# A change to a kernel

A Trainium2 kernel in raw Bass. Each change is traced through the code before it is run; then its result is given, and at the end why.

## The inputs

From the reference program:

~~~python
D_MODEL = 1024
BATCH = 1
SEQ = 512
DEPTH = 1
DEC_BATCH = 1
DEC_SEQ = 32
PAST_LEN = 512
CHUNK = 64
HEAD_DIM = 64
A_HEADS = 8
A_KV = 2
A_GROUP = A_HEADS // A_KV
WINDOW = 128
WIN_CHUNKS = WINDOW // CHUNK
BAND = (WIN_CHUNKS + 1) * CHUNK
B_HEADS = 8
B_KV = 2
B_GROUP = B_HEADS // B_KV
IDX_HEADS = 8
IDX_DIM = 64
TOPK_MAX = 256
Q_BLOCK = 128
N_BUCKETS = 32
MAX_DIST = 128
PLE_DIM = 256
N_GROUPS = 4
EXP_PER_GROUP = 8
N_EXPERTS = N_GROUPS * EXP_PER_GROUP
TOP_K_IN_GROUP = 2
D_EXPERT = 512
MOE_BLOCK = 128
EPS = 1e-6
ATTN_SCALE = HEAD_DIM ** -0.5
IDX_SCALE = IDX_DIM ** -0.5
IDX_HEAD_SCALE = IDX_HEADS ** -0.5
A_Q_W = A_HEADS * HEAD_DIM
A_KV_W = A_KV * HEAD_DIM
B_Q_W = B_HEADS * HEAD_DIM
B_KV_W = B_KV * HEAD_DIM
IDX_Q_W = IDX_HEADS * IDX_DIM
IN_WIDTHS = (A_Q_W, A_KV_W, A_KV_W, B_Q_W, B_KV_W, B_KV_W, IDX_Q_W, IDX_DIM, IDX_HEADS, D_MODEL, D_MODEL)
IN_SPLITS = tuple(int(v) for v in np.cumsum(IN_WIDTHS)[:-1])
IN_W = int(sum(IN_WIDTHS))
~~~

The reference program's inputs, by name, type and shape:

~~~text
x_prompt: float32 [1, 512, 1024]
x_sample: float32 [1, 32, 1024]
cache_win_k: float32 [1, 1, 128, 2, 64]
cache_win_v: float32 [1, 1, 128, 2, 64]
cache_k: float32 [1, 1, 512, 2, 64]
cache_v: float32 [1, 1, 512, 2, 64]
cache_idx_k: float32 [1, 1, 512, 64]
p_prompt: float32 [1, 1, 512, 256]
p_sample: float32 [1, 1, 32, 256]
rel_bias: float32 [32, 16]
g_attn: float32 [1, 1024]
w_in: float32 [1, 1024, 4168]
attn_sink: float32 [1, 8]
w_branch_a: float32 [1, 512, 1024]
w_branch_b: float32 [1, 512, 1024]
w_out: float32 [1, 1024, 1024]
g_ffn: float32 [1, 1024]
w_group: float32 [1, 1024, 4]
b_group: float32 [1, 4]
w_router: float32 [1, 1024, 32]
b_router: float32 [1, 32]
w_up: float32 [1, 32, 1024, 512]
w_gate: float32 [1, 32, 1024, 512]
w_down: float32 [1, 32, 512, 1024]
g_ple: float32 [1, 1024]
w_ple_gate: float32 [1, 1024, 1024]
w_ple: float32 [1, 256, 1024]
g_final: float32 [1024]
~~~

## The kernel

This version passes the check below. Parts that the changes do not touch are left out, as marked.

~~~python
from contextlib import ExitStack
import math
import numpy as np
import concourse.bass as bass
from concourse import mybir
F32 = mybir.dt.float32
BF16 = mybir.dt.bfloat16
F32R = mybir.dt.float32r
I32 = mybir.dt.int32
U32 = mybir.dt.uint32
ALU = mybir.AluOpType
ACT = mybir.ActivationFunctionType
AX = mybir.AxisListType.X
P = 128
D = 1024
KD = D // P
NP = 512
NS = 32
NT = NP + NS
HALF = NT // 2
TILES = 5
ROWS = [P, P, P, P, NS]
PAD = TILES * P
PAST = 512
CHUNK = 64
HD = 64
HEADS = 8
KV = 2
HG = HEADS // KV
WIN = 128
TOPK_P = min(256, NP // 4)
TOPK_S = min(256, (PAST + NS) // 4)
BUCKETS, MAX_DIST = 32, 128
DIST = 384
# ... lines 35 to 40 left out
QW = 256
CHUNKS = 2 * D // QW
# ... lines 43 to 46 left out
IW_SCALE = HEADS ** -0.5 * HD ** -0.5
BLK = 64
MAIN = EXPERTS * BLK
OVER = 2 * NT // BLK
# ... lines 51 to 61 left out
IKW = HD + HEADS
# ... lines 63 to 66 left out
OUTPUTS = [('y_prompt', (1, NP, D)), ('y_sample', (1, NS, D)),
           ('new_win_k_prompt', (1, 1, WIN, KV, HD)), ('new_win_v_prompt', (1, 1, WIN, KV, HD)),
           ('new_k_prompt', (1, 1, NP, KV, HD)), ('new_v_prompt', (1, 1, NP, KV, HD)),
           ('new_idx_k_prompt', (1, 1, NP, HD)),
           ('new_win_k_sample', (1, 1, NS, KV, HD)), ('new_win_v_sample', (1, 1, NS, KV, HD)),
           ('new_k_sample', (1, 1, NS, KV, HD)), ('new_v_sample', (1, 1, NS, KV, HD)),
           ('new_idx_k_sample', (1, 1, NS, HD))]
def bucket_columns():
    rel = np.arange(DIST) - DIST0
# ... lines 76 to 83 left out
class Use:
    def __init__(self, slot, fill, by, out, before):
        self.slot, self.fill, self.by, self.out, self.before = slot, fill, by, out, before
def ring(uses, slots):
    said, done, order = {}, {}, []
    for n, (name, by) in enumerate(uses):
        done[by] = done.get(by, 0) + 1
        before = (order[n - slots].by, order[n - slots].out) if n >= slots else None
# ... lines 92 to 96 left out
WIDE, WIDE_DONE = ring(
    [(('xT', t), 'dve') for t in range(TILES)] + [(('iq', m), 'act') for m in range(4)]
    + [(('ikT', s), 'dve') for s in 'ps']
    + [(('dots', b, h), 'act') for b in BLOCKS for h in range(HEADS)]
    + [(('kbT', s), 'act') for s in 'ps'] + [(('kaT', s), 'act') for s in 'ps']
    + [(('qb', m), 'act') for m in range(4)] + [(('qa', m), 'act') for m in range(4)], 3)
NARROW, NARROW_DONE = ring(
    [('table', 'dve')] + [(('ikw', t), 'dve') for t in range(TILES)]
    + [(('kvb', t), 'act') for t in range(TILES)] + [(('kva', t), 'act') for t in range(TILES)], 2)
UNITS, GROUP_OF, GROUP_UNITS, SET_OF, SET_LAST = [], [], [], [], []
for _br in 'ab':
    for _b in [0, 1, 2, 3, 's']:
        GROUP_UNITS.append([])
        for _j in range(KV if _b == 's' else HEADS):
# ... lines 111 to 126 left out
def unit_keys(br, b):
    if b == 's':
        return WIN + NS if br == 'a' else PAST + NS
# ... lines 130 to 149 left out
def _program(nc, A, ctx):
    free_from = [(nc.sbuf_base + 31) // 32 * 32]
    twins = {}
    def twin(v, stage, lo, hi):
        t = nc.alloc_sbuf_tensor_at(name=f"{v.name}_{stage}_{lo}", shape=[P, hi - lo], dtype=F32R,
                                    offset=address[v.name] + 4 * lo)
        twins.setdefault((v.name, stage), []).append((lo, hi, t))
# ... lines 157 to 162 left out
    def rounded(v, stage="merge"):
        at = v.offset - v.offset // v.ap[0][0] * v.ap[0][0]
        for lo, hi, t in twins[(v.tensor.name, stage)]:
            if lo <= at < hi:
                return bass.AP(tensor=t, offset=v.offset // v.ap[0][0] * (hi - lo) + at - lo,
                               ap=[[hi - lo, v.ap[0][1]]] + [list(x) for x in v.ap[1:]])
    def sem(name):
        return ctx.enter_context(nc.semaphore(name))
    x_nat = sb("x_nat", [P, TILES, D])
    hT = sb("hT", [P, KD, PAD])
    xf = sb("xf", [P, TILES, D])
    g_fin = sb("g_fin", [P, D])
    ident = sb("ident", [P, P])
    identb = sb("identb", [P, P], BF16)
    before = sb("before", [P, P], BF16)
    onesb = sb("onesb", [P, P], BF16)
    gains = sb("gains", [P, 3, KD])
    w_rt = sb("w_rt", [P, KD, GROUPS + EXPERTS])
    b_rt = sb("b_rt", [P, GROUPS + EXPERTS])
    nrm = sb("nrm", [P, 44])
    sink_in = sb("sink_in", [P, HEADS])
    stat = sb("stat", [P, 4, 10, HEADS])
    wts = sb("wts", [P, TILES, 2])
    over_i = sb("over_i", [1, OVER + 1], I32)
    arena = sb("arena", [P, 35700])
    assert free_from[0] <= nc.sbuf_usable_end
# ... lines 189 to 197 stand in the diff
    def at(kb, dims, dt=F32):
        n = int(np.prod(dims)) * (2 if dt == BF16 else 4) // 4
        lo = int(kb * 256)
        assert lo + n <= 35700
        v = arena[:, lo:lo + n]
        v = v.bitcast(dt) if dt != F32 else v
        names = "abcd"[:len(dims)]
        if len(dims) == 1:
            return v
        return v.rearrange(f"p ({' '.join(names)}) -> p {' '.join(names)}",
                           **{k: d for k, d in zip(names[1:], dims[1:])})
    slab = [at(0, [KD, 512]), at(16, [KD, 512])]
    slab_ikw = at(16, [KD, IKW])
    slab_kvb = at(24, [KD, 256])
    slab_kva = at(16, [KD, 256])
    toep = at(32.5, [3, 16, TW], BF16)
    toep_s = at(56.5, [3, 4, WIN + NS], BF16)
    kaT = at(61, [NP + WIN + NS])
    kbT = at(64, [NP + PAST + NS])
    ikT = at(68.5, [NP + PAST + NS])
# ... lines 218 to 234 stand in the diff
    score_s = xf[:, :, :].rearrange("p t n -> p (t n)")[:, KD * NT:KD * NT + PAST + NS]
    def block_score(b):
        if b == 's':
            return NS, PAST + NS, score_s[0:NS, :]
        return P, P * (b + 1), score[:, BLOCKS.index(b), 0:P * (b + 1)]
    kv_hi = {'b': at(32.5, [KD, 256]), 'a': at(40.5, [KD, 256])}
    def plane(h):
        return 2 * (h % HG) + h // HG
    def q_hi(dst, m, k):
# ... lines 244 to 251 left out
    cb_v = kv[:, 4008:4520].rearrange("p (t n) -> p t n", t=4)
    ci_k = kv[:, 4520:5032].rearrange("p (t r n) -> p t r n", t=4, r=2)
    xff = xf[:, :, :].rearrange("p t n -> p (t n)")
    oT = [at(24, [4, NT]), at(88.5, [4, NT])]
    c_gate = [at(0, [KD, QW]), at(32.5, [KD, QW])]
    c_br = [at(8, [4, QW]), at(40.5, [4, QW])]
    c_gate_hi = [at(12, [KD, QW]), at(44.5, [KD, QW])]
    c_br_hi = [at(20, [4, QW]), at(52.5, [4, QW])]
    oT_hi = [at(80, [4, NT]), at(56.5, [4, NT])]
    mT = at(97.25, [KD, NT])
# ... lines 262 to 270 stand in the diff
        n = int(np.prod(dims)) * (2 if dt == BF16 else 4) // 4
        first = rt_at.get(lo, int(lo * 256))
# ... lines 273 to 279 stand in the diff
    pick = stat[:, :, :, :].rearrange("p a b c -> p (a b c)").rearrange("p (t k e) -> p t k e", t=TILES, k=2)
    gather_of, scatter_of = rt(keep, [PAIRS + OVER]).bitcast(U32), rt(keep, [COLS]).bitcast(U32)
    gather_now, scatter_now = rt(keep, [1]).bitcast(U32), rt(keep, [1]).bitcast(U32)
    rt_place, rt_mark, rt_pos = rt(keep, [BLK]), rt(keep, [TILES, 2]), rt(keep, [TILES, 2])
    rt_ge, rt_e21, rt_sum = rt(keep, [TILES, GROUPS]), rt(keep, [TILES, 1]), rt(keep, [TILES, 1])
    rt_lg = rt(work, [TILES, 8 + GROUPS + EXPERTS])
    rt_top, rt_gm = rt(work, [TILES, 16]), rt(work, [TILES, 8])
    rt_el, rt_t1, rt_t2 = rt(work, [EXPERTS + 8]), rt(work, [EXPERTS + 8]), rt(work, [EXPERTS + 8])
    rt_free, rt_pen = rt(work, [8 + GROUPS]), rt(work, [GROUPS])
    place_hot = rt(work, [2, 2, BLK])
    rt_thr, rt_step, rt_cnt = rt(work, [PER]), rt(work, [OVER]), rt(work, [EXPERTS])
    rt_cmp = rt(work, [EXPERTS, PER])
    rt_over = rt(work, [1])
# ... lines 293 to 299 stand in the diff
    hid = [xm[:, 0:256], xm[:, 256:512]]
    hidT = [xm[:, 512 + 256 * s:768 + 256 * s].rearrange("p (c t) -> p c t", c=2) for s in range(2)]
    ye = [xm[:, 1024:1536], xm[:, 1536:2048]]
    ot_at = [D]
    def over_rt(dims):
        n = int(np.prod(dims))
        v = xff[:, ot_at[0]:ot_at[0] + n]
        ot_at[0] += n
        assert ot_at[0] <= 3 * D
        names = "ab"[:len(dims)]
        return v if len(dims) == 1 else v.rearrange("p (a b) -> p a b", a=dims[0])
    ot_place, ot_prod = over_rt([2 * TILES, BLK]), over_rt([2 * TILES, EXPERTS])
    ot_col, ot_mark = over_rt([2 * TILES, OVER]), over_rt([2 * TILES])
    ot_nov, ot_end, ot_d, ot_zero = (over_rt([EXPERTS]) for _ in range(4))
    ot_si, ot_at_col, ot_row, ot_sel = over_rt([2 * TILES]).bitcast(I32), over_rt([2 * TILES]), over_rt([2 * TILES]), over_rt([2 * TILES])
    ot_ti = over_rt([OVER]).bitcast(I32)
# ... lines 316 to 330 stand in the diff
        return ps[:, 2 * slot:2 * slot + 2, :].rearrange("p b n -> p (b n)")
    def scores_at(u):
        first = score_banks(u)[0]
        return ps[:, first:first + 2, :].rearrange("p b n -> p (b n)") if first < 3 else ps[:, 3, :]
    def by_half(v):
        return v.rearrange("p (a n) -> p a n", a=2)
    def banks(w, lo=0, hi=P):
        return w[lo:hi].rearrange("p (a n) -> p a n", a=2)[:, :, 0:HALF]
    ys = nc.dram_tensor("expert_rows", [4 * NT, D // 2], F32, kind="Internal").ap()
    xn_d = nc.dram_tensor("normed_rows", [NT, D], F32, kind="Internal").ap()
    toep_d = nc.dram_tensor("toeplitz", [3, 16, P, DIST], BF16, kind="Internal").ap()
# ... lines 342 to 344 left out
    slab_in = {n: sem(f"slab_in_{n}") for n in ['iq', 'ikw', 'kvb', 'qb', 'kva', 'qa']}
# ... lines 346 to 349 left out
    f_high, f_split, sw_high, sw_split = (sem(n) for n in ["f_high", "f_split", "sw_high", "sw_split"])
    wide_full, wide_out = sem("wide_full"), {'dve': sem("wide_out_dve"), 'act': sem("wide_out_act")}
    narrow_full, narrow_out = sem("narrow_full"), {'dve': sem("narrow_out_dve"), 'act': sem("narrow_out_act")}
# ... lines 353 to 355 left out
    tabp_ready = sem("tabp_ready")
# ... lines 357 to 369 left out
    late_full, late_out = sem("late_full"), {'dve': sem("late_out_dve"), 'act': sem("late_out_act")}
# ... lines 371 to 400 left out
    def _(sp):
# ... lines 402 to 406 left out
        for n, g in enumerate(['g_attn', 'g_ffn', 'g_ple']):
            load(gains[:, n, :], A[g][0].rearrange("(p c) -> p c", c=KD), gains_in)
        load(onehot[0:BUCKETS, :], A['bucket_of_distance'], table_in)
        load(relb[0:BUCKETS, :], A['rel_bias'], table_in)
        load(slab[0], w_in[:, :, C_IQ:C_IQ + 512], slab_in['iq'])
        load(slab_ikw, w_in[:, :, C_IK:C_IK + IKW], slab_in['ikw'])
        load(slab_kvb, w_in[:, :, C_KVB:C_KVB + 256], slab_in['kvb'])
# ... lines 414 to 425 left out
        load(g_fin[:, :], A['g_final'].unsqueeze(0).to_broadcast([P, D]), consts_in)
        load(sink_in[:, :], A['attn_sink'].to_broadcast([P, HEADS]), consts_in)
        sp.wait_ge(tabp_ready, 1)
        for r in range(3):
            load(toep_d[r], tabp[0:16, r, :].unsqueeze(1).to_broadcast([16, P, DIST]), toep_out)
        sp.wait_ge(wide_full, WIDE[('iq', 3)].fill)
        load(slab[0], w_in[:, :, C_QB:C_QB + 512], slab_in['qb'])
        sp.wait_ge(wide_full, WIDE[('ikT', 'p')].fill)
        load(slab_kva, w_in[:, :, C_KVA:C_KVA + 256], slab_in['kva'])
        sp.wait_ge(narrow_full, NARROW[('kva', 4)].fill)
        load(slab[1], w_in[:, :, C_QA:C_QA + 512], slab_in['qa'])
        sp.wait_ge(toep_out, 48)
        load(toep, bass.AP(tensor=toep_d.tensor, offset=toep_d[0].offset + P,
                           ap=[[DIST - 1, P], [16 * P * DIST, 3], [P * DIST, 16], [1, TW]]), toep_in)
        for hh in range(HG):
            for r in range(3):
                load(toep_s[32 * hh:32 * hh + NS, r],
                     bass.AP(tensor=toep_d.tensor, offset=toep_d[0].offset + (16 * r + hh) * P * DIST + P,
                             ap=[[DIST - 1, NS], [HG * P * DIST, 4], [1, WIN + NS]]), toep_in)
        def load_chunk(q):
            k, col = q % 2, q % 4 * QW
            load(c_gate[k], w_in[:, :, (C_GA, C_GB)[q // 4] + col:(C_GA, C_GB)[q // 4] + col + QW], chunk_in[k])
            for g in range(KV):
                load(c_br[k][g * HD:(g + 1) * HD], A[('w_branch_a', 'w_branch_b')[q // 4]][0].rearrange(
                    "(g h d) n -> g d h n", g=KV, h=HG)[g][:, :, col:col + QW], chunk_in[k])
        sp.wait_ge(wide_full, WIDE[('qa', 3)].fill)
# ... lines 452 to 454 left out
        for k in range(4):
            load(w_o[k], A['w_out'][0].rearrange("(c p) n -> p c n", p=P)[:, :, k * QW:(k + 1) * QW], w_o_in)
# ... lines 457 to 459 left out
        for q in range(2, CHUNKS):
            sp.wait_ge(late_full, LATE[('b' + 'ab'[(q - 2) // 4], (q - 2) % 4 * 2 + 1)].fill)
# ... lines 462 to 465 left out
        def load_dn(k, e):
            parts = len(w_dn[k])
            for h in range(parts):
                load(w_dn[k][h], A['w_down'][0, bass.ds(e, 1)].rearrange("e (h c p) n -> h p (e c) n", h=parts, p=P)[h], dn_in[k])
        sp.wait_ge(late_full, LATE[('bb', 7)].fill)
# ... lines 471 to 475 left out
        for e in range(1, PLACES):
            for n, m in enumerate(('w_gate', 'w_up')):
# ... lines 478 to 498 left out
        with sp.If(n_over > 0):
            sp.wait_ge(ov['table'], 2)
            with sp.Fori(0, n_over) as k:
# ... lines 502 to 505 left out
                load(w_dn[0][0], A['w_down'][0, bass.ds(e, 1)].rearrange("e (c p) n -> p (e c) n", p=P), ov['in'])
        sp.wait_ge(ov['free'], n_over + 1)
        load(w_pl, A['w_ple'][0].rearrange("(c p) n -> p c n", p=P), w_pl_in)
        for s in range(2):
            sp.wait_ge(ye_stored[s], 16 * PAIRS)
        for t in range(TILES):
            load(yg[t][0:ROWS[t]], ys.rearrange("(t k h) n -> t k (h n)", k=2, h=2)[tok(t)], gathered[t])
# ... lines 513 to 519 left out
    def _(pool):
        n = [0]
        def link(ins):
            n[0] += 1
            ins.then_inc(pool_step, 1)
            pool.wait_ge(pool_step, n[0])
        link(pool.memset(ident[:, :], 0.0))
        link(pool.affine_select(out=ident[:, :], in_=ident[:, :], compare_op=ALU.not_equal, fill=1.0, base=0,
                                pattern=[[-1, P]], channel_multiplier=1))
        link(pool.memset(onesb[:, :], 1.0))
# ... lines 530 to 554 stand in the diff
                low(s[:, 0:4, m * P:(m + 1) * P], q_hi(dst, m, 0), "front")
                low(s[:, 4:8, m * P:(m + 1) * P], q_hi(dst, m, 1), "front").then_inc(sw_split, 1)
        query_weights_low(3, slab[0], qb)
        pool.wait_ge(narrow_out['act'], NARROW[('kvb', 4)].out)
        for nm, c in (('new_k', 0), ('new_v', P)):
            store(A[nm + '_prompt'][0, 0].rearrange("(t s) k d -> s t (k d)", s=P), kv_b[:, 0:4, c:c + P])
            store(A[nm + '_sample'][0, 0].rearrange("s k d -> s (k d)"), kv_b[0:NS, 4, c:c + P])
        pool.wait_ge(narrow_out['act'], NARROW[('kva', 4)].out)
        for nm, c in (('new_win_k', 0), ('new_win_v', P)):
            store(A[nm + '_prompt'][0, 0].rearrange("s k d -> s (k d)"), kv_a[:, 3, c:c + P])
            store(A[nm + '_sample'][0, 0].rearrange("s k d -> s (k d)"), kv_a[0:NS, 4, c:c + P])
        query_weights_low(7, slab[1], qx)
        pool.wait_ge(sw_split, 10)
        for q, dst in (('qb', qb), ('qa', qx)):
            for m in range(4):
                pool.wait_ge(wide_full, WIDE[(q, m)].fill)
# ... lines 571 to 574 left out
        for k in range(8):
            pool.wait_ge(o_high, k + 1)
            low(oT[k // 4][:, k % 4, :], oT_hi[k // 4][:, k % 4, :]).then_inc(o_split, 1)
# ... lines 578 to 593 left out
        token_bound, row_bound = pool.to_reg(NT - 1), pool.to_reg(4 * NT - 1)
# ... lines 595 to 631 left out
    def _(pe):
# ... lines 633 to 637 left out
        def project(slot, lhs, n_lhs, s_in, col):
            w = wide(slot)
            for c in range(KD):
                for a in range(2):
                    mm = pe.matmul(w[:, a * 512:a * 512 + HALF], lhs(c), hT[:, c, a * HALF:(a + 1) * HALF],
                                   start=c == 0, stop=c == KD - 1)
            return mm
        def by_token(dst, s, n, t):
            for c in range(KD):
                mm = pe.matmul(dst[0:ROWS[t], 0:n], hT[:, c, tok(t)], s[:, c, 0:n], start=c == 0, stop=c == KD - 1)
            return mm
        pe.wait_ge(consts_ready, 1)
        for t in range(TILES):
# ... lines 651 to 653 left out
            for c in range(KD):
                mm = pe.transpose(w[:, c, 0:r], xf[0:r, t, c:D:KD], ident[0:r, 0:r])
            mm.then_inc(wide_full, 1)
        pe.wait_ge(table_in, 32)
        open_slot(NARROW, 'table', narrow_out)
        pe.matmul(ps[0:16, 6, 0:DIST], relb[0:BUCKETS, :], onehot[0:BUCKETS, :], start=True, stop=True)\
            .then_inc(narrow_full, 1)
        pe.wait_ge(slab_in['iq'], 16)
# ... lines 662 to 665 left out
        pe.wait_ge(slab_in['ikw'], 16)
        for t in range(TILES):
            slot = open_slot(NARROW, ('ikw', t), narrow_out)
            by_token(ps[:, 6 + slot, :], slab_ikw, IKW, t).then_inc(narrow_full, 1)
        w = wide(open_slot(WIDE, ('ikT', 'p'), wide_out))
        pe.wait_ge(narrow_out['dve'], NARROW[('ikw', 4)].out)
# ... lines 672 to 678 left out
        pe.transpose(w[:, PAST:PAST + NS], ik_n[0:NS, 4, :], ident[0:NS, 0:NS]).then_inc(wide_full, 1)
        pe.wait_ge(wide_out['act'], WIDE[('iq', 3)].out)
        pe.wait_ge(wide_out['dve'], WIDE[('ikT', 's')].out)
        for b in BLOCKS:
            for h in range(HEADS):
                w = wide(open_slot(WIDE, ('dots', b, h), wide_out))
                if b == 's':
                    pe.matmul(w[0:NS, 0:PAST], qx[:, h, NP:NT], ikT[:, NP:NP + PAST], start=True, stop=True)
                    mm = pe.matmul(w[0:NS, PAST:PAST + NS], qx[:, h, NP:NT], ikT[:, NP + PAST:NP + PAST + NS],
                                   start=True, stop=True)
                else:
                    mm = pe.matmul(w[:, 0:P * (b + 1)], qx[:, h, tok(b)], ikT[:, 0:P * (b + 1)], start=True, stop=True)
                mm.then_inc(wide_full, 1)
        pe.wait_ge(f_split, KD)
        for br, s, c_k, kv_n in (('b', slab_kvb, cb_k, kv_b), ('a', slab_kva, None, kv_a)):
            pe.wait_ge(sw_split, 'ba'.index(br) + 1)
# ... lines 695 to 701 stand in the diff
            w = wide(open_slot(WIDE, ('k' + br + 'T', 'p'), wide_out))
            pe.wait_ge(narrow_out['act'], NARROW[('kv' + br, 4)].out)
            for t in range(4):
                mm = pe.transpose(w[:, t * P:(t + 1) * P], kv_n[:, t, 0:P], ident[:, :])
            mm.then_inc(wide_full, 1)
            w = wide(open_slot(WIDE, ('k' + br + 'T', 's'), wide_out))
            past = PAST if br == 'b' else WIN
            for t in range(past // P):
                pe.transpose(w[:, t * P:(t + 1) * P], cb_k[:, t, :] if br == 'b' else ca_k, ident[:, :])
            pe.transpose(w[:, past:past + NS], kv_n[0:NS, 4, 0:P], ident[0:NS, 0:NS]).then_inc(wide_full, 1)
        for n, (q, s, dst) in enumerate((('qb', slab[0], qb), ('qa', slab[1], qx))):
            for m in range(4):
                w = wide(open_slot(WIDE, (q, m), wide_out))
# ... lines 715 to 721 stand in the diff
                                           stop=c == KD - 1 and k == 2)
                mm.then_inc(wide_full, 1)
        for by in ('dve', 'act'):
            pe.wait_ge(wide_out[by], WIDE_DONE[by])
            pe.wait_ge(narrow_out[by], NARROW_DONE[by])
        def scores(u):
            br, b, j = UNITS[u]
            if banks_before(u) is not None:
                pe.wait_ge(exp_done, banks_before(u) + 1)
# ... lines 731 to 737 left out
            q, kT = (qx, kaT) if br == 'a' else (qb, kbT)
            for lo in range(0, n, 512):
                hi = min(n, lo + 512)
                if b == 's':
                    for hh in range(HG):
                        pe.matmul(w[32 * hh:32 * hh + NS, lo:hi], q[:, 2 * hh + j, NP:NT], kT[:, NP + lo:NP + hi],
                                  start=True, stop=False)
                else:
                    k0 = P * (b + 1) - n
                    pe.matmul(w[:, lo:hi], q[:, j, tok(b)], kT[:, k0 + lo:k0 + hi], start=True, stop=False)
            wb = WIN + NS if b == 's' else min(n, TW)
            for r in range(3):
                if b == 's':
                    tp = toep_s[:, r, 2 * (br == 'b') + j, :]
                else:
                    hd = HEADS * (br == 'b') + (j % 2) * HG + j // 2
                    tp = toep[:, r, hd, TW - wb:TW]
                cuts = sorted({n - wb, n} | {c for c in (512,) if n - wb < c < n})
                for lo, hi in zip(cuts, cuts[1:]):
                    mm = pe.matmul(w[:, lo:hi], identb[:, :], tp[:, lo - (n - wb):hi - (n - wb)], start=False,
                                   stop=br == 'a' and r == 2)
            if br == 'b':
                m0, _ = MSK[b]
                for lo in range(0, n, 512):
                    hi = min(n, lo + 512)
                    mm = pe.matmul(w[:, lo:hi], identb[:, :], msk[:, m0 + lo:m0 + hi], start=False, stop=True)
# ... lines 764 to 768 left out
        def turn(u):
# ... lines 770 to 779 left out
            for k in range((n + P - 1) // P):
                m = min(P, n - k * P)
                mm = pe.transpose(w[0:m, off + k * P:off + (k + 1) * P], pr[u % 3][:, k * P:k * P + m], ident[:, :])
            mm.then_inc(pt_full, 1)
        def weigh(u):
# ... lines 785 to 791 left out
            for k in range(tiles):
                m = min(P, n - k * P)
                for h in range(KV):
                    if b != 's':
                        v, rhs = kv_n[:, b + 1 - tiles + k, P:2 * P], pT_sb[k2][:, h, k].rearrange("p a n -> p (a n)")
                        cols = slice(j // 4 * 2 * P, (j // 4 + 1) * 2 * P)
                    else:
                        v, rhs = (c_v[k] if m == P else kv_n[0:m, 4, P:2 * P]), pT_s[k2][0:m, h, k]
                        cols = slice(0, P)
                    mm = pe.matmul(ps[h * HD:(h + 1) * HD, 6 + g % 2, cols], v[:, h * HD:(h + 1) * HD], rhs,
# ... lines 802 to 812 left out
        def three(w, hi, lo, cols, x_hi, x_lo, planes):
            for c in range(planes):
                for k, (st, mv) in enumerate(((hi, x_hi), (hi, x_lo), (lo, x_hi))):
                    for a in range(2):
                        mm = pe.matmul(w[:, a * 512:a * 512 + HALF], rounded(st[:, c, cols]),
                                       rounded(mv[:, c, a * HALF:(a + 1) * HALF]), start=c == 0 and k == 0,
                                       stop=c == planes - 1 and k == 2)
            return mm
        pe.wait_ge(ot_out, len(GROUP_UNITS))
        for q in range(CHUNKS):
            k, n = q % 2, q // 4
            br = 'ab'[n]
            for j in range(2):
                m, cols = q % 4 * 2 + j, slice(j * P, (j + 1) * P)
# ... lines 827 to 833 stand in the diff
                if m == 0:
                    pe.wait_ge(o_split, 4 * (n + 1))
                three(w, c_br_hi[k], c_br[k], cols, oT_hi[n], oT[n], 4).then_inc(late_full, 1)
        def out_quarter(w, t, q):
            for m in range(KD):
                if t == 0 and q == 0:
                    pe.wait_ge(m_split, m + 1)
                for k, (st, mv) in enumerate(((mT_hi[m], w_o_hi[q]), (mT_hi[m], w_o[q]), (mT[:, m, :], w_o_hi[q]))):
                    mm = pe.matmul(w[:, q * QW:(q + 1) * QW], rounded(st[:, tok(t)]), rounded(mv[:, m, :]),
                                   start=m == 0 and k == 0, stop=m == KD - 1 and k == 2)
            return mm
        def quarters(w, st, parts, stage):
            for c in range(KD):
                for k in range(2):
                    for q in range(4):
                        mm = pe.matmul(w[32 * q:32 * q + NS, 0:QW], st[:, c, :],
                                       rounded(parts(q)[k][:, c, :], stage).bitcast(F32), start=c == 0 and k == 0,
                                       stop=c == KD - 1 and k == 1)
            return mm
        def turn_rows(i, slot):
# ... lines 854 to 857 left out
            for c in range(KD):
                mm = pe.transpose(w[:, c, 0:r], x_nat[0:r, t, c:D:KD], ident[0:r, 0:r])
# ... lines 860 to 889 left out
        quarters(wide(1), mT_s, lambda q: (w_o_hi[q], w_o[q]), "merge").then_inc(rows_full, 1)
# ... lines 891 to 937 left out
        def rows_turned(k):
            w = wide(0).rearrange("p (c t) -> p c t", c=KD)
            for c in range(KD):
                mm = pe.transpose(w[:, c, :], xs[k][:, c:D:KD], ident[:, :])
# ... lines 942 to 952 left out
        def dn_at(k, c):
            per = 4 // len(w_dn[k])
            return w_dn[k][c // per][:, c % per, :]
# ... lines 956 to 961 left out
        def pair(i, j, more):
# ... lines 963 to 972 left out
            for s in range(2):
# ... lines 974 to 977 left out
                pe.wait_ge(dn_in[k], use * (16 * len(w_dn[k])))
# ... lines 979 to 1008 left out
        for half, ts in enumerate(([0, 1, 2, 3], [4])):
# ... lines 1010 to 1015 left out
        def project_p(t):
            w = wide(open_slot(LAST, ('pp', t), last_out))
            for q in range(4):
                dst = w[:, q * QW:(q + 1) * QW] if t < TILES - 1 else w[32 * q:32 * q + NS, 0:QW]
                for c in range(2):
                    mm = pe.matmul(dst, pT[:, c, tok(t)], w_pl[:, c, q * QW:(q + 1) * QW], start=c == 0, stop=c == 1)
            mm.then_inc(last_full, 1)
        def turn_third(t):
# ... lines 1024 to 1026 left out
            for c in range(KD):
                mm = pe.transpose(w[:, c, 0:n], x3n[t % 2][0:n, c:D:KD], ident[0:n, 0:n])
            mm.then_inc(last_full, 1)
        def gate(t):
            w = wide(open_slot(LAST, ('gate', t), last_out))
            if t == TILES - 1:
                pe.wait_ge(last_out['dve'], LAST[('h3T', t)].out)
                quarters(w, hT[:, :, tok(t)], lambda q: (w_pg_hi[:, :, q * QW:(q + 1) * QW], w_pg[:, :, q * QW:(q + 1) * QW]),
# ... lines 1035 to 1037 left out
            for q in range(4):
                cols = slice(q * QW, (q + 1) * QW)
                if t == 0:
                    pe.wait_ge(w_pg_split, q + 1)
                for c in range(KD):
                    for k, (st, mv) in enumerate(((h3_hi[t % 2][:, c, :], w_pg_hi), (h3_hi[t % 2][:, c, :], w_pg),
                                                  (hT[:, c, tok(t)], w_pg_hi))):
                        mm = pe.matmul(w[:, q * QW:(q + 1) * QW], rounded(st, "gate"), rounded(mv[:, c, cols], "gate"),
# ... lines 1046 to 1060 left out
    def _(act):
        def close(plan, name, full):
            u = plan[name]
            act.wait_ge(full, u.fill)
# ... lines 1065 to 1068 left out
        for t in (0, 1, 2, 4):
            act.wait_ge(x_in[t], 16)
            r = ROWS[t]
            act.activation(xf[0:r, t, :], x_nat[0:r, t, :], ACT.Square, accum_out=nrm[0:r, t:t + 1]).then_inc(squares, 1)
        act.wait_ge(rstd_ready, 1)
        for t in (0, 2, 4):
            r = ROWS[t]
            act.activation(xf[0:r, t, :], x_nat[0:r, t, :], ACT.Copy, scale=nrm[0:r, t:t + 1]).then_inc(xn_ready['act'], 1)
        def high(dst, src, stage="merge"):
            return act.activation(rounded(dst, stage), src, ACT.Copy)
# ... lines 1079 to 1096 stand in the diff
                w = wide(close(WIDE, ('dots', b, h), wide_full))
                if n >= 3:
                    act.wait_ge(relu_used, n - 2)
                rows, keys = (NS, PAST + NS) if b == 's' else (P, P * (b + 1))
                act.activation(rl[0:rows, n % 3, 0:keys], w[0:rows, 0:keys], ACT.Relu).then_inc(wide_out['act'], 1)
                n += 1
        act.wait_ge(slab_in['kva'], 16)
        high(kv_hi['a'], slab_kva, "front").then_inc(sw_high, 1)
        for br, dst, past in (('b', kbT, PAST), ('a', kaT, WIN)):
            kv_n = kv_b if br == 'b' else kv_a
            for t in range(TILES):
                slot = NARROW[('kv' + br, t)].slot
                act.wait_ge(narrow_full, NARROW[('kv' + br, t)].fill)
# ... lines 1110 to 1115 left out
            if br == 'b':
                act.wait_ge(slab_in['qb'], 16)
                query_weights_high(slab[0], qb)
        act.wait_ge(slab_in['qa'], 16)
        query_weights_high(slab[1], qx)
        for q, dst in (('qb', qb), ('qa', qx)):
# ... lines 1122 to 1129 left out
        def copy_turned(u):
# ... lines 1131 to 1135 left out
            act.activation(pT_sb[k2][:, j % 2, 0:tiles, j // 2 % 2, :],
# ... lines 1137 to 1139 left out
        for u, (br, b, j) in enumerate(UNITS):
# ... lines 1141 to 1144 left out
            act.activation(pr[u % 3][:, 0:keys], scores_at(u)[:, 0:keys], ACT.Exp, bias=stat[:, 0, g, j:j + 1],
                           accum_out=stat[:, 1, g, j:j + 1]).then_inc(exp_done, 1)
            if br == 'a':
                c = HEADS + j if b == 's' else j
# ... lines 1149 to 1153 left out
            if odd == 1 and KD <= k < KD + 4:
                act.wait_ge(ot_out, len(GROUP_UNITS) // 2)
                high(oT_hi[0][:, k - KD, :], oT[0][:, k - KD, :]).then_inc(o_high, 1)
# ... lines 1157 to 1159 left out
        def chunk_highs(q):
            k = q % 2
            act.wait_ge(chunk_in[k], 48 * (q // 2 + 1))
            high(c_gate_hi[k], c_gate[k]).then_inc(chunk_high, 1)
            high(c_br_hi[k], c_br[k]).then_inc(chunk_high, 1)
        def gate(q, j):
            n = 2 * q + j
            w = wide(close(LATE, ('g' + 'ab'[q // 4], n % KD), late_full))
# ... lines 1168 to 1170 left out
        def merged_high(m):
            act.wait_ge(late_out['dve'], LATE[('bb', m)].out)
            high(mT_hi[m], mT[:, m, :])
            act.activation(mT_s[:, m, :], mT[:, m, NP:NT], ACT.Copy).then_inc(m_high, 1)
        def w_out_high(k):
            high(w_o_hi[k], w_o[k]).then_inc(w_o_high, 1)
        chunk_highs(0)
        act.wait_ge(ot_out, len(GROUP_UNITS))
        for q in range(CHUNKS):
# ... lines 1180 to 1182 left out
            else:
                act.wait_ge(w_o_in, 64)
                act.wait_ge(late_full, LATE[('bb', 5)].fill)
                for k in range(3):
                    w_out_high(k)
            if q in (1, 2):
                for k in (2 * q - 2, 2 * q - 1):
                    high(oT_hi[1][:, k, :], oT[1][:, k, :]).then_inc(o_high, 1)
# ... lines 1191 to 1254 left out
        for q in range(4):
            cols = slice(q * QW, (q + 1) * QW)
            high(w_pg_hi[:, :, cols], w_pg[:, :, cols], "gate").then_inc(w_pg_high, 1)
# ... lines 1258 to 1267 left out
        for half, (lo, cols) in enumerate(((0, NP), (NP, NS))):
            w = wide(close(LAST, ('pT', half), last_full)).rearrange("p (c t) -> p c t", c=2)
            act.activation(pT[:, :, lo:lo + cols], w[:, :, 0:cols], ACT.Copy).then_inc(last_out['act'], 1)
        def project_p(t):
# ... lines 1272 to 1274 left out
            else:
                for q in range(4):
                    ins = act.activation(xf[0:NS, t, q * QW:(q + 1) * QW], w[32 * q:32 * q + NS, 0:QW], ACT.Copy)
# ... lines 1278 to 1282 left out
        def third_squares(t):
            if t >= 2:
                act.wait_ge(last_full, LAST[('h3T', t - 2)].fill)
            squares_of(t, x3_ready, x3n[t % 2], 10 + t, x3_squares)
        def third_scale(t):
            act.wait_ge(x3_rstd, t + 1)
            n = ROWS[t]
            act.activation(x3n[t % 2][0:n, :], x_nat[0:n, t, :], ACT.Copy, scale=nrm[0:n, 10 + t:11 + t])\
                .then_inc(x3n_ready, 1)
        def third_high(t):
# ... lines 1293 to 1295 left out
            if t >= 2:
                act.wait_ge(last_full, LAST[('gate', t - 2)].fill)
            high(h3_hi[t % 2], hT[:, :, tok(t)], "gate").then_inc(h3_high, 1)
# ... lines 1299 to 1308 left out
        for t in range(TILES):
# ... lines 1310 to 1317 left out
            else:
                for q in range(4):
                    ins = act.activation(sgl[t][0:NS, q * QW:(q + 1) * QW], w[32 * q:32 * q + NS, 0:QW], ACT.Sigmoid)
# ... lines 1321 to 1328 left out
    def _(dve):
# ... lines 1330 to 1334 left out
        def close(plan, name, full):
            u = plan[name]
            dve.wait_ge(full, u.fill)
            return u.slot
        def rstd(r, col, done=None, n=1):
            v, y, z = nrm[0:r, col:col + n], nrm[0:r, 32:32 + n], nrm[0:r, 38:38 + n]
            link(dve.tensor_scalar(v, v, 1.0 / D, EPS, ALU.mult, ALU.add))
# ... lines 1342 to 1356 left out
        def turned(w, r, t, g):
            return dve.tensor_tensor(hT[:, :, t * P:t * P + r], w.rearrange("p (c t) -> p c t", c=KD)[:, :, 0:r],
# ... lines 1359 to 1373 left out
        close(NARROW, 'table', narrow_full)
        dve.tensor_copy(tab[0:16, :], ps[0:16, 6, 0:DIST]).then_inc(narrow_out['dve'], 1)
        dve.wait_ge(narrow_out['dve'], NARROW['table'].out)
        link(dve.tensor_tensor(nrm[0:16, 31:32], tab[0:16, 0:1], nrm[0:16, 30:31], ALU.mult))
        link(dve.tensor_scalar(tab[0:16, :], tab[0:16, :], nrm[0:16, 31:32], None, ALU.subtract))
        for r in range(3):
            ins = dve.tensor_copy(tabp[0:16, r, :], tab[0:16, :])
            if r == 2:
                ins.then_inc(tabp_ready, 1)
                break
            link(ins)
            link(dve.tensor_copy(tab2[0:16, :], tabp[0:16, r, :]))
            link(dve.tensor_tensor(tab[0:16, :], tab[0:16, :], tab2[0:16, :], ALU.subtract))
# ... lines 1387 to 1390 left out
        for t in range(TILES):
            r = ROWS[t]
            slot = close(NARROW, ('ikw', t), narrow_full)
# ... lines 1394 to 1400 left out
        dve.tensor_copy(ikT[:, NP:NP + PAST + NS], w[:, 0:PAST + NS]).then_inc(wide_out['dve'], 1)
        dve.wait_ge(narrow_out['dve'], NARROW_DONE['dve'])
        k = 0
        for b in BLOCKS:
            rows, keys, sc = block_score(b)
            t = 4 if b == 's' else b
            for h in range(HEADS):
                dve.wait_ge(wide_out['act'], WIDE[('dots', b, h)].out)
                a, wt = rl[0:rows, k % 3, 0:keys], iw_n[0:rows, t, h:h + 1]
# ... lines 1410 to 1418 left out
        dve.tensor_copy(sinks[:, 0:HEADS].rearrange("p (h g) -> p h g", g=KV),
                        sink_in[:, :].rearrange("p (g h) -> p h g", g=KV))
        for hh in range(HG):
            dve.tensor_copy(sinks[32 * hh:32 * hh + NS, HEADS:HEADS + KV], sink_in[32 * hh:32 * hh + NS, hh:HEADS:HG])
# ... lines 1423 to 1446 left out
        dve.memset(toep[0:CHUNK, 0, 0:HEADS, TW - CHUNK:TW], BIG)
        dve.memset(toep[CHUNK:P, 0, 0:HEADS, 0:CHUNK], BIG).then_inc(toep_ready, 1)
# ... lines 1449 to 1454 left out
        def max_with_sink(u):
            br, b, j = UNITS[u]
            if br == 'a':
                c, nm = HEADS + j if b == 's' else j, stat[:, 0, GROUP_OF[u], j:j + 1]
                dve.wait_ge(rowmax_step, u + 1)
                dve.tensor_tensor(nm, nm, nsinks[:, c:c + 1], ALU.min).then_inc(max_ready, 1)
        def copy_turned(u):
# ... lines 1462 to 1470 left out
            if b != 's':
                ins = dve.tensor_copy(pT_sb[k2][:, j % 2, 0:full // P, j // 2 % 2, :], src)
            else:
                dve.tensor_copy(pT_s[k2][:, j, 0:full // P, :], src)
                ins = dve.tensor_copy(pT_s[k2][0:rest, j, full // P, :], w[0:rest, off + full:off + full + P])
# ... lines 1476 to 1490 left out
        def normalise(u):
            br, b, j = UNITS[u]
            v = pr[u % 3][:, 0:unit_keys(br, b)]
            dve.wait_ge(inv_step, u + 1)
            dve.tensor_scalar(v, v, stat[:, 3, GROUP_OF[u], j:j + 1], None, ALU.mult).then_inc(p_ready, 1)
        def copy_outputs(g):
# ... lines 1497 to 1499 left out
            if b == 's':
                dve.tensor_copy(o[:, :, NP:NT], ps[:, 6 + g % 2, 0:P].rearrange("p (h n) -> p h n", h=HG))\
# ... lines 1502 to 1527 left out
        def low(v, hi, stage="merge"):
            return dve.tensor_tensor(rounded(v, stage), v, rounded(hi, stage).bitcast(F32), ALU.subtract)
        def chunk_lows(q):
            k = q % 2
            for part, (v, hi) in enumerate(((c_gate[k], c_gate_hi[k]), (c_br[k], c_br_hi[k]))):
                dve.wait_ge(chunk_high, 2 * q + part + 1)
                low(v, hi).then_inc(chunk_split, 1)
        def merge(q, j):
            br, m = 'ab'[q // 4], (2 * q + j) % KD
            v = sg[m % 2]
            w = wide(close(LATE, ('b' + br, m), late_full))
# ... lines 1539 to 1544 left out
        def merged_low(m):
            dve.wait_ge(m_high, m + 1)
            low(mT[:, m, :], mT_hi[m]).then_inc(m_split, 1)
        def w_out_low(k):
            dve.wait_ge(w_o_high, k + 1)
            low(w_o[k], w_o_hi[k]).then_inc(w_o_split, 1)
        chunk_lows(0)
        for q in range(CHUNKS):
            merge(q, 0)
# ... lines 1554 to 1561 left out
            merge(q, 1)
# ... lines 1563 to 1570 left out
        def add_rows(i, slot):
# ... lines 1572 to 1576 left out
            else:
                for q in range(4):
                    ins = dve.tensor_copy(xf[0:NS, t, q * QW:(q + 1) * QW], w[32 * q:32 * q + NS, 0:QW])
# ... lines 1580 to 1585 left out
        def choose(i):
# ... lines 1587 to 1604 left out
            link(dve.scalar_tensor_tensor(pick[0:r, t, 1, :], t2[:, 0:EXPERTS], TAKEN, pick[0:r, t, 0, :], ALU.is_equal,
                                          ALU.subtract))
# ... lines 1607 to 1653 left out
        dve.tensor_tensor(rt_ge, rt_lg[:, :, 8:8 + GROUPS], rt_gm[:, :, 7:8].to_broadcast([P, TILES, GROUPS]), ALU.subtract)
        dve.tensor_tensor(rt_e21, rt_top[:, :, 8:9], rt_top[:, :, 7:8], ALU.subtract).then_inc(rt_exp_in, 1)
        def turned_rows(dst, src, cols):
            return dve.tensor_tensor(dst, src, gains[:, 1, :].unsqueeze(2).to_broadcast([P, KD, cols]), ALU.mult)
# ... lines 1658 to 1701 left out
        with dve.If(n_over > 0):
# ... lines 1703 to 1707 left out
            after(dve.tensor_tensor(ot_d, ot_end, ot_nov, ALU.subtract))
# ... lines 1709 to 1745 left out
        def add_experts(t):
# ... lines 1747 to 1749 left out
            link(dve.scalar_tensor_tensor(x, yg[t][0:r, 0, :], wts[0:r, t, 0:1], x, ALU.mult, ALU.add))
            dve.scalar_tensor_tensor(x, yg[t][0:r, 1, :], wts[0:r, t, 1:2], x, ALU.mult, ALU.add).then_inc(x3_ready, 1)
# ... lines 1752 to 1754 left out
        def third_low(t):
            if t < TILES - 1:
                dve.wait_ge(h3_high, t + 1)
                low(hT[:, :, tok(t)], h3_hi[t % 2], "gate").then_inc(h3_split, 1)
        def gate_weights_low(q):
            cols = slice(q * QW, (q + 1) * QW)
            dve.wait_ge(w_pg_high, q + 1)
            low(w_pg[:, :, cols], w_pg_hi[:, :, cols], "gate").then_inc(w_pg_split, 1)
# ... lines 1763 to 1810 left out
~~~

## The check

Each version is built for the chip and then run in the instruction-level simulator with its race detector on. The run must end, and the outputs must be finite and agree with the reference within bounds. A version can fail by a data race, a semaphore race, a deadlock, NaN or inf, wrong values, a read of memory that it has not written, or a refusal by the build. The simulator fills memory that was never written with NaN and refuses most reads of bytes that still belong to an earlier tile.

## Change 1, to the kernel above

~~~diff
--- before.py
+++ after.py
@@ -189,9 +189,9 @@
     for v in (hT, xf):
         for stage in ("merge", "gate"):
             twin(v, stage, 0, 5 * D)
-    for lo, hi in ((0, 24), (24, 32.5), (32.5, 56.5), (56.5, 65), (70.5, 78.5), (80, 97), (97.25, 114.25), (114.5, 138.5)):
+    for lo, hi in ((0, 24), (24, 32.5), (32.5, 56.5), (56.5, 65), (70.5, 78.5), (80, 97), (97.25, 114.25), (114.25, 139.25)):
         twin(arena, "merge", int(lo * 256), int(hi * 256))
-    for lo, hi in ((0, 16), (16, 24), (24, 32), (32.5, 40.5), (40.5, 48.5), (80, 97.5), (97.5, 115)):
+    for lo, hi in ((0, 16), (16, 24), (24, 32), (32.5, 40.5), (40.5, 48.5), (80, 97), (97.25, 114.25)):
         twin(arena, "front", int(lo * 256), int(hi * 256))
     for lo, hi in ((0, 32), (70.5, 78.5), (80, 112)):
         twin(arena, "gate", int(lo * 256), int(hi * 256))
@@ -218,17 +218,19 @@
     msk = at(73, [P + 256 + 384 + 512 + PAST + NS], BF16)
     MSK = {0: (0, P), 1: (P, 256), 2: (P + 256, 384), 3: (P + 640, 512), 's': (P + 1152, PAST + NS)}
     qx = at(80, [HEADS, NT])
-    qb = at(97.5, [HEADS, NT])
-    score = at(115, [3, PAST + NS])
-    rl = at(124, [3, PAST + NS])
-    pT_sb = [at(115 + 8 * k, [KV, 4, 2, P]) for k in range(2)]
-    pT_s = [at(115 + 8 * k, [KV, 5, P]) for k in range(2)]
-    pr = [at(131 + 2.125 * k, [PAST + NS]) for k in range(3)]
-    tab = at(131, [DIST])
-    tab2 = at(132.5, [DIST])
-    tabp = at(134, [3, DIST], BF16)
-    onehot = at(115, [DIST])
-    relb = at(117, [16])
+    qb = at(97.25, [HEADS, NT])
+    hb = hT[:, :, :].rearrange("p c t -> p (c t)")
+    hT_lo = at(114.25, [KD, NT])
+    score = hb[:, 0:3 * (PAST + NS)].rearrange("p (b n) -> p b n", b=3)
+    rl = hb[:, 2304:2304 + 3 * (PAST + NS)].rearrange("p (b n) -> p b n", b=3)
+    pT_sb = [hb[:, 2048 * k:2048 * (k + 1)].rearrange("p (h b s n) -> p h b s n", h=KV, b=4, s=2) for k in range(2)]
+    pT_s = [hb[:, 2048 * k:2048 * k + KV * 5 * P].rearrange("p (h b n) -> p h b n", h=KV, b=5) for k in range(2)]
+    pr = [at(131.25 + 2.125 * k, [PAST + NS]) for k in range(3)]
+    tab = at(131.25, [DIST])
+    tab2 = at(132.75, [DIST])
+    tabp = at(134.25, [3, DIST], BF16)
+    onehot = at(136.5, [DIST])
+    relb = at(138, [16])
     sinks = at(139, [HEADS + 2])
     nsinks = at(139.1, [HEADS + 2])
     hT_f = xf[:, :, :].rearrange("p t n -> p (t n)")[:, 0:KD * NT].rearrange("p (c n) -> p c n", c=KD)
@@ -262,9 +264,9 @@
     mT_hi = [at(24, [4, NT])[:, m, :] for m in range(4)] + [at(80, [4, NT])[:, m, :] for m in range(4)]
     sg = [at(65, [NT]), at(67.125, [NT])]
     mT_s = at(69.25, [KD, NS])
-    w_o = [at(114.5, [KD, QW]), at(122.5, [KD, QW]), at(130.5, [KD, QW]), at(70.5, [KD, QW])]
+    w_o = [hb[:, KD * QW * k:KD * QW * (k + 1)].rearrange("p (c n) -> p c n", c=KD) for k in range(2)]
+    w_o += [at(131.25, [KD, QW]), at(70.5, [KD, QW])]
     w_o_hi = [at(0, [KD, QW]), at(8, [KD, QW]), at(16, [KD, QW]), at(88.5, [KD, QW])]
-    hb = hT[:, :, :].rearrange("p c t -> p (c t)")
     rt_at = {}
     def rt(pool, dims, dt=F32):
         lo, hi = pool
@@ -273,7 +275,7 @@
         rt_at[lo] = first + n
         assert rt_at[lo] <= int(hi * 256)
         return at(first / 256, dims, dt)
-    work, keep = (65, 69.25), (138.5, 139.45)
+    work, keep = (65, 69.25), (130.25, 131.25)
     x_turned = [hb[:, 4 * D:5 * D].rearrange("p (c t) -> p c t", c=KD), xf[:, 4, :].rearrange("p (c t) -> p c t", c=KD),
                 at(78.5, [KD, NS])]
     turned_in = {0: x_turned[0], 1: x_turned[0], 2: x_turned[1], 3: x_turned[0], 4: x_turned[2]}
@@ -293,7 +295,7 @@
     picks = at(69.25, [TILES, EXPERTS], BF16)
     rt_ti = at(69.75, [EXPERTS]).bitcast(I32)
     w_gu = [at(32.5, [2, KD, DE]), at(0, [2, KD, DE]), at(80, [2, KD, DE])]
-    w_dn = [[hb[:, 0:4 * D].rearrange("p (c n) -> p c n", c=4)], [at(114.5, [4, D])], [at(70.5, [2, D]), at(130.5, [2, D])]]
+    w_dn = [[at(114.25, [4, D])], [hb[:, 0:4 * D].rearrange("p (c n) -> p c n", c=4)], [at(70.5, [2, D]), at(131.25, [2, D])]]
     xsT = hb[:, 4 * D:5 * D].rearrange("p (c t) -> p c t", c=KD)
     xs = [xf[:, k, :] for k in range(3)]
     xm = xff[:, 3 * D:5 * D]
@@ -316,15 +318,15 @@
     ot_exp = over_rt([OVER])[0:1]
     ot_ends = xff[0:1, 2 * D + 400:2 * D + 400 + OVER * EXPERTS].rearrange("p (k e) -> p k e", k=OVER)
     assert ot_at[0] <= 2 * D + 400
-    yg = [at(kb, [2, D]) for kb in (32.5, 40.5, 48.5, 56.5, 114.5)]
+    yg = [at(kb, [2, D]) for kb in (32.5, 40.5, 48.5, 56.5, 114.25)]
     sgl = [yg[t][:, 1, :] for t in range(TILES)]
     yo = [yg[t][:, 0, :] for t in range(TILES)]
     w_pg = at(80, [KD, D])
     w_pg_hi = at(0, [KD, D])
     p_nat = at(70.5, [TILES, PLE])
-    w_pl = at(122.5, [2, D])
+    w_pl = at(122.25, [2, D])
     pT = at(65, [2, NT])
-    x3n = [at(130.5, [D]), at(134.5, [D])]
+    x3n = [at(131.25, [D]), at(135.25, [D])]
     h3_hi = [at(70.5, [KD, P]), at(74.5, [KD, P])]
     ps = ctx.enter_context(nc.psum_tensor("ps", [P, 8, 512], F32))
     def wide(slot):
@@ -530,25 +532,27 @@
         link(pool.tensor_copy(identb[:, :], ident[:, :]))
         link(pool.affine_select(out=before[:, :], in_=onesb[:, :], compare_op=ALU.is_gt, fill=0.0, base=0,
                                 pattern=[[1, P]], channel_multiplier=-1))
-        pool.memset(hT[:, :, NT:PAD], 0.0)
         link(pool.memset(nrm[:, 30:31], 1.0))
         pool.affine_select(out=nrm[:, 30:31], in_=nrm[:, 30:31], compare_op=ALU.is_ge, fill=0.0, base=-HEADS,
                            pattern=[[0, 1]], channel_multiplier=1).then_inc(consts_ready, 1)
         pool.memset(qx, 0.0).then_inc(q_zeroed, 1)
         def store(dst, src):
             pool.dma_start(dst, src).then_inc(kv_stored, 16)
+        def low_of(out, v, hi, stage="merge"):
+            return pool.tensor_tensor(rounded(out, stage), v, rounded(hi, stage).bitcast(F32), ALU.subtract)
+        pool.wait_ge(tabp_ready, 1)
+        for c in range(KD):
+            pool.wait_ge(f_high, c + 1)
+            low_of(hT_lo[:, c, :], hT[:, c, 0:NT], hT_f[:, c, :]).then_inc(f_split, 1)
+        pool.wait_ge(sw_high, 1)
+        low_of(slab_kvb, slab_kvb, kv_hi['b'], "front").then_inc(sw_split, 1)
         pool.wait_ge(narrow_out['dve'], NARROW[('ikw', 4)].out)
         store(A['new_idx_k_prompt'][0, 0].rearrange("(t s) d -> s t d", s=P), ik_n[:, 0:4, 0:HD])
         store(A['new_idx_k_sample'][0, 0], ik_n[0:NS, 4, 0:HD])
         def low(v, hi, stage="merge"):
             return pool.tensor_tensor(rounded(v, stage), v, rounded(hi, stage).bitcast(F32), ALU.subtract)
-        pool.wait_ge(narrow_full, NARROW[('ikw', 4)].fill)
-        for c in range(KD):
-            pool.wait_ge(f_high, c + 1)
-            low(hT[:, c, 0:NT], hT_f[:, c, :]).then_inc(f_split, 1)
-        for part, (v, br) in enumerate(((slab_kvb, 'b'), (slab_kva, 'a'))):
-            pool.wait_ge(sw_high, part + 1)
-            low(v, kv_hi[br], "front").then_inc(sw_split, 1)
+        pool.wait_ge(sw_high, 2)
+        low(slab_kva, kv_hi['a'], "front").then_inc(sw_split, 1)
         def query_weights_low(first, s, dst):
             for m in range(4):
                 pool.wait_ge(sw_high, first + m)
@@ -695,7 +699,7 @@
             for t in range(TILES):
                 slot = open_slot(NARROW, ('kv' + br, t), narrow_out)
                 for c in range(KD):
-                    for k, (st, mv) in enumerate(((hT_f, kv_hi[br]), (hT_f, s), (hT, kv_hi[br]))):
+                    for k, (st, mv) in enumerate(((hT_f, kv_hi[br]), (hT_f, s), (hT_lo, kv_hi[br]))):
                         mm = pe.matmul(ps[0:ROWS[t], 6 + slot, 0:256], rounded(st[:, c, tok(t)]),
                                        rounded(mv[:, c, :], "front"), start=c == 0 and k == 0, stop=c == KD - 1 and k == 2)
                 mm.then_inc(narrow_full, 1)
@@ -715,7 +719,7 @@
                 pe.wait_ge(sw_split, 3 + 4 * n + m)
                 for c in range(KD):
                     hi, lo = q_hi(dst, m, c // 4)[:, c % 4, :], s[:, c, m * P:(m + 1) * P]
-                    for k, (st, mv) in enumerate(((hi, hT_f), (hi, hT), (lo, hT_f))):
+                    for k, (st, mv) in enumerate(((hi, hT_f), (hi, hT_lo), (lo, hT_f))):
                         for a in range(2):
                             mm = pe.matmul(w[:, a * 512:a * 512 + HALF], rounded(st, "front"),
                                            rounded(mv[:, c, a * HALF:(a + 1) * HALF]), start=c == 0 and k == 0,
@@ -827,7 +831,7 @@
                 if j == 0:
                     pe.wait_ge(chunk_split, 2 * q + 1)
                 w = wide(open_slot(LATE, ('g' + br, m), late_out))
-                three(w, c_gate_hi[k], c_gate[k], cols, hT_f, hT, KD).then_inc(late_full, 1)
+                three(w, c_gate_hi[k], c_gate[k], cols, hT_f, hT_lo, KD).then_inc(late_full, 1)
                 w = wide(open_slot(LATE, ('b' + br, m), late_out))
                 if j == 0:
                     pe.wait_ge(chunk_split, 2 * q + 2)
@@ -1079,18 +1083,19 @@
         act.wait_ge(wide_out['dve'], WIDE[('xT', 4)].out)
         for c in range(KD):
             high(hT_f[:, c, :], hT[:, c, 0:NT]).then_inc(f_high, 1)
+        act.wait_ge(slab_in['kvb'], 16)
+        high(kv_hi['b'], slab_kvb, "front").then_inc(sw_high, 1)
         act.wait_ge(q_zeroed, 1)
         def halves(dst, w, m, scale):
             act.activation(by_half(dst[0:HD, 2 * m, :]), banks(w, 0, HD), ACT.Copy, scale=scale)
             return act.activation(by_half(dst[HD:P, 2 * m + 1, :]), banks(w, HD, P), ACT.Copy, scale=scale)
         for m in range(4):
             halves(qx, wide(close(WIDE, ('iq', m), wide_full)), m, 1.0).then_inc(wide_out['act'], 1)
-        act.wait_ge(slab_in['kvb'], 16)
-        high(kv_hi['b'], slab_kvb, "front").then_inc(sw_high, 1)
         def query_weights_high(s, dst):
             for m in range(4):
                 high(q_hi(dst, m, 0), s[:, 0:4, m * P:(m + 1) * P], "front")
                 high(q_hi(dst, m, 1), s[:, 4:8, m * P:(m + 1) * P], "front").then_inc(sw_high, 1)
+        act.wait_ge(f_split, KD)
         n = 0
         for b in BLOCKS:
             for h in range(HEADS):
~~~

### Trace

1. Inventory.
- Twins: merge (114.5,138.5) becomes (114.25,139.25); the front twins become (80,97) and (97.25,114.25).
- Layout: `qb` moves to 97.25. `hT_lo` is new at 114.25. `score`, `rl`, `pT_sb`, `pT_s` move into `hT` through `hb`. `pr`, `tab`, `tab2`, `tabp`, `onehot`, `relb` move into 131.25 and up.
- `w_o[0:2]` go to `hb`, `w_o[2]` to 131.25, `keep` to (130.25,131.25). `w_dn[0]` and `w_dn[1]` exchange memories; `yg[4]`, `w_pl`, `x3n` shift.
- Pool: the pad memset of `hT` goes, the lows of `hT` go to `hT_lo`, kvb's low comes earlier, a `tabp_ready` wait is added and a `narrow_full` wait removed.
- PE reads `hT_lo` in three places. ACT makes kvb's high earlier and waits `f_split` before the dots.

2. Space. `hT_lo` is 8*544 = 4352 floats, 17 KiB, so 29248..33600, ending at 131.25. `w_o[2]` and `x3n[1]` end at 139.25 = 35648, below 35700. `pr` ends at 131.25+6.375 = 137.625. `tab` 131.25..132.75, `tab2` ..134.25, `tabp` (2304 bytes) ..136.5, `onehot` ..138, `relb` ..138.0625: disjoint. `keep` holds 256 floats where it held 243, so its assert holds. In `hb` (5120 floats), `score` is 0..1632, `rl` 2304..3936, `pT_sb` 0..4096, and `pT_s` reaches 2048+1280. All fit.

3. Twins. `rounded(hT_lo[:, c, :])` finds at = 29248+544c in merge (29248,35648). `w_o[2]` starts at 33600, inside it. `w_o[0]` and `w_o[1]` belong to tensor `hT`, which has a merge twin over 0..5120; offsets 0 and 2048 with row 5120 map unchanged. `qb` starts at 97.25 in the front twin. The body of `q_hi` is left out; its uses pass `dst`. Every PE reader of `hT_lo` uses stage merge, the stage in which `low_of` writes it, so the float32r operands are written as float32r.

4. Removed memset. Does anything read `hT[:, :, 544:640]`? `turned` writes t*P..t*P+r, for t=4 512..544. `project` reads up to 2*HALF = 544. `by_token` with `tok(4)` feeds an output of ROWS[4] = 32 partitions, so it must be 32 wide. `high` reads 0:NT. The new buffers crossing the pad columns are written before use: `score` by DVE, `rl` by Relu, `pT` by the copies, `w_o` and `w_dn[1]` by DMA. No NaN comes from there.

5. First use of `hT` as scratch. ACT writes `rl` over `hT` while pool, PE and ACT itself may have been reading it. Pool: `act.wait_ge(f_split, KD)` needs all eight `low_of`, each incrementing on its own completion. PE: the first `close(WIDE, ('dots', ...))` waits for a dots matmul issued behind iq, ikw and ikT, and matmuls complete in order, so those reads are over. ACT's own high reads are covered, since each `f_split` follows an `f_high`. DVE writes `score` only after waiting `wide_out['act']` for dots, which lies behind ACT's wait. Its own `turned` writes precede `wide_out['dve']` for xT 4, which ACT waited on. That closes for all four engines.

6. Removed `narrow_full` wait. It kept pool's in-place overwrite of `hT` behind the ikw matmuls. The output is now `hT_lo`, and `hT` is only read beside PE, so nothing needs it. The former owners of 114.25..131.25 up to the attention, among them `onehot`, `score`, `rl`, `pT` and the top of `qb`, have all moved out. Pool's operands are in SBUF and elementwise per partition, so the Trainium skill's caution about GPSIMD cores reading another core's partitions is not met.

7. Could the new waits form a cycle? Pool waits `tabp_ready`; DVE gives it after the xT tiles and the table. PE's table matmul needs `table_in` 32 and a slot; `consts_ready` and `q_zeroed` are issued by pool before its wait. ACT's `f_high` needs xT 4 out. ACT's kvb high needs `slab_in['kvb']`, loaded by SP ahead of its `tabp_ready` wait. ACT then drains iq and waits `f_split`, which needs only pool. PE waits for slots at dots until ACT arrives. No edge returns.

8. Counts. `sw_high` order on ACT: kvb 1, kva 2, qb 3..6, qa 7..10. Pool waits 1, 2, then first=3 and first=7. `sw_split`: kvb 1, kva 2, queries up to 10. PE waits 1, 2 and 3+4n+m. Each value has one producer sequence. Writing `kv_hi['b']` (32.5..40.5) earlier meets no printed early user; `toep` lands there only after the `('kva', 4)` fill.

9. Attention buffers. `pT_sb[0]` still covers `score` and `pT_sb[1]` still covers `rl`, the pairing of the former layout, so the same order of handovers is needed. PE's projections now use `hT_lo` and `hT_f`, and the late gates use `hT_lo`, so overwriting `hT` with P-transposes loses nothing. `pr[2]` (135.5..137.625) covers part of `onehot` and part of `tabp`. The table matmul precedes the first scores on PE, and the `tabp` DMAs end before SP's `toep_out` 48 wait, which precedes the toeplitz load that scores use.

10. `w_o`. One loop loads all four behind a wait in lines left out. `w_o[0]` and `w_o[1]` cover exactly the two `pT_sb` buffers, as their predecessors did apart from fractions; `w_o[2]` covers `pr`. It now also covers `sinks` and `nsinks` (139..139.14). Those are read only for branch a, whose units all precede branch b's, and `pr` itself is used to the last b unit, so a wait that frees `pr` frees the sinks.

11. Experts. `w_dn[0]` (114.25..130.25) covers `hT_lo`. SP waits `LATE[('bb', 7)].fill`, issued after the last gate matmul, before the first load. `w_dn[1]` in `hb[0:4096]` covers `w_o[0:2]`, the same relation as before in the other memory. `w_dn[2]` covers `w_o[3]` and `w_o[2]`, as before. `xsT` and `x_turned[0]` at 4096..5120 stay clear. List lengths remain 1, 1, 2, so `dn_in` counts hold. The overflow loop loads `w_dn[0][0]`, now under `w_pl` and `yg[4]`; SP waits `ov['free']` n_over+1 before `w_pl` and `ye_stored` before `yg`. The `h3T` writes into `hT` come after x3, which needs the gathered expert rows, so `w_dn[1]` is over.

12. `keep` at 33344..33600 overlaps `hT_lo` plane 7, columns 288..543, live until the last gate of branch b. Is anything in `keep` written earlier? Values derived from routing need the merged output and are safe. Constants such as `rt_place` are written in lines left out (578 to 593 or 1607 to 1653). The `work` tiles beside them overlay `sg`, live until the last merge, so their writers need a wait past it. Whether `keep`'s constants stand behind that same wait cannot be seen.

13. Weighing. No printed line gives a fault. The riskiest new access is ACT's `rl` write into `hT` while pool and PE read it, closed by `act.wait_ge(f_split, KD)` with the dots fill. The remaining doubt is an early constant written into `keep` over `hT_lo`, which would appear as a data race. The forecast is a pass.

Verdict before the run: it passes the check (chance of passing: 80 in 100).

### Result

The version passed the check. It also gave the right result on a Trainium2 chip.

## Why change 1 passed

A near version failed with a data race:

~~~text
RaceCondition: Single-core race (core 0)
WRITE(hT_50) without proper synchronization with prior op READ(hT_50) which is Pool instruction #17, but this WRITE is only synchronized with Pool instructions through #13.
Prior Instruction I-420 :  PL TensorTensor wait:S[f_high]>=4 out=[dt.float32r@arena_65_merge_29248_77_set+1632:[[6400, 128], [1, 544]]] in=[dt.float32@hT_50_set+1920:[[5120, 128], [1, 544]], dt.float32@xf_51_merge_0_68_set+1632:[[5120, 128], [1, 544]]] op=AluOpType.subtract  update:S[f_split]++1
[cut]
~~~

From that version to this one:

~~~diff
--- before.py
+++ after.py
@@ -1096,4 +1096,5 @@
                 high(q_hi(dst, m, 0), s[:, 0:4, m * P:(m + 1) * P], "front")
                 high(q_hi(dst, m, 1), s[:, 4:8, m * P:(m + 1) * P], "front").then_inc(sw_high, 1)
+        act.wait_ge(f_split, KD)
         n = 0
         for b in BLOCKS:
~~~

The riskiest point is scratch moving into `hT` while Pool still reads it. `rl` starts at `hb` element 2304. `low_of(hT_lo[:, c, :], hT[:, c, 0:NT], ...)` at c=3 reads `hT` from 3*640 = 1920 to 2464, so `rl` overlaps it. `act.wait_ge(f_split, KD)`, placed before the dots loop, holds ACT's Relu until all eight subtractions have completed.

The near version lacks only that line. Its message gives the read: Pool #17, wait `f_high` >= 4, input `hT_50_set+1920`, hence c=3. The cut message does not print the writer. It is likely the Relu into `rl`, because `score` ends at 1632, below this read's first element 1920, and the added wait stands just before the Relus. The writer was synchronized with Pool only through #13; likely that is the `q_zeroed` memset, the one Pool result ACT had waited for there.

The rule comes from the message, with the overlap from the code: a write must be ordered after the completion of another engine's read of the same bytes. The architecture page says the engines are ordered only by semaphores. `f_high` runs from ACT to Pool and says nothing of Pool's finish. PE's reads are covered by the dots fill, and DVE's `score` writes by `wide_out['act']`. In the kernel before the change `score` and `rl` lay in `arena` at 115 and 124, away from `hT`.

The trace in hindsight. The forecast was right. Step 5 decided it: it named ACT's `rl` write against Pool's reads and closed it with `act.wait_ge(f_split, KD)`, the very line whose absence gave the race. Recounted: `hT_lo` 29248..33600, `keep` 33344..33600 (plane 7 from column 288), `rl` 2304..3936, `pr` ending at 137.625, `w_o[2]` ending at 35648. Step 12's doubt about an early write into `keep` rested on left-out lines; the pass settles it for the checker, and the chip run gave the right result. Steps 3 and 10 also leaned on left-out lines, for `q_hi` and for the wait before the `w_o` loads.

To carry over. When scratch buffers move into a tensor that another engine still reads, find for each new writer the wait on the last reader's completion; a semaphore that only let the reader start does not serve.
